# A change to a kernel

A Trainium2 kernel in raw Bass. Each change is traced through the code before it is run; then its result is given, and at the end why.

## The inputs

From the reference program:

~~~python
D_MODEL = 1024
BATCH = 1
SEQ = 256
DEPTH = 2
CHUNK = 64
Q_BLOCK = 128
PLE_DIM = 256
ROPE_THETA = 10000.0
EPS = 1e-6
MLA_HEADS = 8
MLA_NOPE_DIM = 64
MLA_ROPE_DIM = 32
MLA_QK_DIM = MLA_NOPE_DIM + MLA_ROPE_DIM
MLA_V_DIM = 64
MLA_Q_RANK = 256
MLA_KV_RANK = 128
DIFF_HEADS = 4
DIFF_HEAD_DIM = 64
DIFF_V_DIM = 2 * DIFF_HEAD_DIM
MIX_WIDTH = MLA_HEADS * MLA_V_DIM + DIFF_HEADS * DIFF_V_DIM
IN_SPLITS = (MLA_Q_RANK, MLA_KV_RANK, MLA_ROPE_DIM,
             DIFF_HEADS * 2 * DIFF_HEAD_DIM, DIFF_HEADS * 2 * DIFF_HEAD_DIM,
             DIFF_HEADS * DIFF_V_DIM)
IN_WIDTH = sum(IN_SPLITS)
N_GROUPS = 4
EXPERTS_PER_GROUP = 8
TOP_K_IN_GROUP = 2
EXPERT_FF = 256
kernel_name = "hymba_mla_diffattn_hier_moe_ple"
_drawn_inputs = setup_inputs
def setup_inputs(seed: int = 0) -> dict:
    key = jax.random.key(seed)
    ks = iter(jax.random.split(key, 40))
    f32 = jnp.float32
    def nrm(shape, scale):
        return jax.random.normal(next(ks), shape, f32) * scale
    def gain(shape):
        return 1.0 + 0.02 * jax.random.normal(next(ks), shape, f32)
    L, D = DEPTH, D_MODEL
    x = nrm((BATCH, SEQ, D), 1.0)
    p = nrm((DEPTH, BATCH, SEQ, PLE_DIM), 1.0)
    offset = jax.random.randint(next(ks), (BATCH, 1), 0, 64, dtype=jnp.int32) * CHUNK
    positions = (offset + jnp.arange(SEQ, dtype=jnp.int32)[None, :]).astype(jnp.int32)
    G, EP, F = N_GROUPS, EXPERTS_PER_GROUP, EXPERT_FF
    return {
        "x": x,
        "p": p,
        "positions": positions,
        "attn_norm": gain((L, D)),
        "w_in": nrm((L, D, IN_WIDTH), D ** -0.5),
        "q_a_norm": gain((L, MLA_Q_RANK)),
        "w_uq": nrm((L, MLA_Q_RANK, MLA_HEADS * MLA_QK_DIM), MLA_Q_RANK ** -0.5),
        "kv_a_norm": gain((L, MLA_KV_RANK)),
        "w_ukv": nrm((L, MLA_KV_RANK, MLA_HEADS * (MLA_NOPE_DIM + MLA_V_DIM)), MLA_KV_RANK ** -0.5),
        "mla_q_norm": gain((L, MLA_QK_DIM)),
        "mla_k_norm": gain((L, MLA_QK_DIM)),
        "diff_q_norm": gain((L, DIFF_HEAD_DIM)),
        "diff_k_norm": gain((L, DIFF_HEAD_DIM)),
        "lambda_q1": nrm((L, DIFF_HEAD_DIM), 0.1),
        "lambda_k1": nrm((L, DIFF_HEAD_DIM), 0.1),
        "lambda_q2": nrm((L, DIFF_HEAD_DIM), 0.1),
        "lambda_k2": nrm((L, DIFF_HEAD_DIM), 0.1),
        "diff_subln": gain((L, DIFF_V_DIM)),
        "w_out": nrm((L, MIX_WIDTH, D), MIX_WIDTH ** -0.5),
        "ffn_norm": gain((L, D)),
        "w_group": nrm((L, D, G), D ** -0.5),
        "b_group": nrm((L, G), 0.01),
        "w_router": nrm((L, D, G * EP), D ** -0.5),
        "b_router": nrm((L, G * EP), 0.01),
        "w_gate": nrm((L, G, EP, D, F), D ** -0.5),
        "w_up": nrm((L, G, EP, D, F), D ** -0.5),
        "w_down": nrm((L, G, EP, F, D), F ** -0.5),
        "ple_norm": gain((L, D)),
        "w_ple_gate": nrm((L, D, D), D ** -0.5),
        "w_ple_proj": nrm((L, PLE_DIM, D), PLE_DIM ** -0.5),
    }
def setup_inputs(seed=0):
    import zlib
    import numpy as np
    out = dict(_drawn_inputs(seed))
    spreads = {}
    factors = {'q_a_norm': 5.594,
     'kv_a_norm': 3.321,
     'mla_q_norm': 3.603,
     'mla_k_norm': 5.144,
     'b_group': 4.369,
     'b_router': 3.794,
     'ple_norm': 8.0}
    for name, (base, spread) in spreads.items():
        noise = np.random.default_rng([zlib.crc32(name.encode()), seed]).standard_normal(out[name].shape)
        drawn = base * np.exp(spread * noise) if base else spread * noise
        out[name] = __import__('jax').numpy.asarray(drawn.astype(out[name].dtype))
    for name, factor in factors.items():
        out[name] = (out[name] * factor).astype(out[name].dtype)
    return out
~~~

## The kernel

This version passes the check below. Parts that the changes do not touch are left out, as marked.

~~~python
import math
from contextlib import ExitStack
# ... lines 3 to 8 stand in the diff
AX = mybir.AxisListType
ds = bass.ds
P = 128
D = 1024
SEQ = 256
DEPTH = 2
TT = SEQ // P
KD = D // P
CHUNK = 64
EPS = 1e-6
PLE = 256
MH, NOPE, ROPE, MV = 8, 64, 32, 64
MQK = NOPE + ROPE
QR, KVR = 256, 128
DH, DHD = 4, 64
DV = 2 * DHD
MAPS = 2 * DH
SPLITS = [(0, 416), (416, 928), (928, 1440), (1440, 1952)]
NG, NEG, FF = 4, 8, 256
NE = NG * NEG
KF = FF // P
BLK = 64
# ... lines 31 to 39 stand in the diff
C_IOTA = C_MV + CHUNK
C_FM = C_IOTA + NSLOT
# ... lines 42 to 48 stand in the diff
TWO_PI_3 = 2.0 * math.pi - TWO_PI_1 - TWO_PI_2
ROUND = 12582912.0
PI = 3.1415925
def constants():
# ... lines 53 to 61 left out
    c[:, C_IOTA:C_IOTA + NSLOT] = np.arange(NSLOT)
    c[:, C_FM:C_FM + HB] = np.float32(10000.0) ** (-np.arange(0, ROPE, 2, dtype=np.float32) / ROPE)
# ... lines 64 to 72 stand in the diff
        kinds = [("z0", 2), ("z1", 2), ("z2", 2), ("z3", 2), ("uq", 1), ("ukv", 1), ("out0", 2), ("out1", 2)]
        kinds += [(("expert", e), 3) for e in range(NE)]
# ... lines 75 to 94 stand in the diff
T_BANK = (3, 4)
O_BANK = (1, 2)
DISP_BANK = (6, 7, 0, 1, 2, 3, 6, 7)
YT_BANK = (0, 1, 2, 3, 6, 7, 0, 1)
class Stage:
    def __init__(self, sem, n):
        self.sem, self.n = sem, n
    def at(self, layer, k=None):
        return self.sem, layer * self.n + (self.n if k is None else k)
def trunk_kernel(nc, x, p, positions, attn_norm, w_in, q_a_norm, w_uq, kv_a_norm, w_ukv, mla_q_norm,
# ... lines 105 to 107 left out
    with ExitStack() as ctx:
        def sb(name, shape, dt=F32):
            return ctx.enter_context(nc.sbuf_tensor(name, shape, dt))
        def sem(name):
            return ctx.enter_context(nc.semaphore(name))
        def stage(name, n):
            return Stage(sem(name), n)
        ctx.enter_context(nc.allow_non_contiguous_dma(reason="gains with one value per partition"))
        PS = ctx.enter_context(nc.psum_tensor("PS", [P, 8, CB], F32))
        ring = sb("ring", [P, RING * SLOT])
        cst = sb("cst", [P, NCONST])
# ... lines 119 to 131 left out
        g_diff = sb("g_diff", [P, DEPTH, 2, 2, DHD])
        bias = sb("bias", [P, DEPTH, NG + NE])
        w_rt = sb("w_rt", [P, DEPTH, KD, NG + NE])
# ... lines 135 to 141 stand in the diff
        trig_m = sb("trig_m", [P, 2, TT, 2, HB])
        trig_d = sb("trig_d", [P, 2, TT, 2, HD])
# ... lines 144 to 152 left out
        odr = sb("odr", [P, TT * DH])
# ... lines 154 to 160 stand in the diff
            v = area[:, used[0]:used[0] + n]
            used[0] += n
            assert used[0] <= AREA, used[0]
            return v
# ... lines 165 to 170 left out
        rtmp = part(1024)
# ... lines 172 to 186 left out
        ocat = sb("ocat", [P, TT, D])
        ocf = ocat[:, :, :].rearrange("p t n -> p (t n)")
# ... lines 189 to 203 left out
        used[0] = 0
        mTs = part(KD * (NSLOT + BLK)).rearrange("p (k s) -> p k s", k=KD)
        yTs = part(KD * (NSLOT + BLK)).rearrange("p (k s) -> p k s", k=KD)
# ... lines 207 to 231 stand in the diff
        one = {k: sem("one_" + k) for k in ("pow", "posf", "pTc0", "lamp", "lame", "ang", "sin", "trig", "gains")}
# ... lines 233 to 284 left out
        s_ctl = stage("ctl", 1)
# ... lines 286 to 288 left out
        s_Gc = stage("Gc", 1)
        s_disp = stage("disp", KD)
# ... lines 291 to 301 stand in the diff
        s_cmb = stage("cmb", 4)
        s_pp = stage("pp", 4)
        s_gt = stage("gt", 4)
        s_sg = stage("sg", 4)
        s_fin = stage("fin", 4)
        stored = sem("stored")
# ... lines 308 to 317 stand in the diff
            if idx < 4:
                a = 2 * (idx % 2)
# ... lines 320 to 338 stand in the diff
                    src = w_in[layer].rearrange("(p k) n -> p k n", k=KD)[:, :, a:b]
                    dst = slots(item, KD, b - a)
                elif kind == "uq":
                    src = w_uq[layer].rearrange("(p k) n -> p k n", k=2)
                    dst = slots(item, 2, MH * MQK)
                elif kind == "ukv":
                    src = w_ukv[layer]
                    dst = ring[:, s * SLOT:s * SLOT + 1024]
                elif kind[:3] == "out" or kind[:4] == "gate":
                    c = int(kind[-1])
                    w = w_out if kind[:3] == "out" else w_ple_gate
                    src = w[layer].rearrange("(p k) n -> p k n", k=KD)[:, :, c * CB:(c + 1) * CB]
                    dst = slots(item, KD, CB)
                else:
# ... lines 353 to 361 stand in the diff
                        dst = ring[:, s * SLOT:(s + 1) * SLOT]
                    else:
# ... lines 364 to 384 stand in the diff
                    sp.dma_start(out[0, t * P:(t + 1) * P, c * CB:(c + 1) * CB],
                                 h[:, t, c * CB:(c + 1) * CB]).then_inc(stored, 16)
            sp.wait_ge(stored, 16 * 2 * TT)
        @block.gpsimd
        def _(pool):
            chain = [0]
            s_chain = sem_pool
            def link(ins):
                chain[0] += 1
                ins.then_inc(s_chain, 1)
                pool.wait_ge(s_chain, chain[0])
            nc.gpsimd.memset(expo[:, :], -0.5).then_inc(one["pow"], 1)
            pool.wait_ge(one["pow"], 1)
            def root(dst, src, n, wait, done):
                pool.wait_ge(*wait)
                nc.gpsimd.tensor_tensor(dst, src, expo[:, 0:n], ALU.pow).then_inc(done.sem, 1)
            for l in range(DEPTH):
                root(rstd[:, :], mstat[:, :], TT, s_ms.at(l, 1), s_rs)
                pool.wait_ge(one["trig"], 6)
                pool.wait_ge(loaded["small"], 16 * N_SMALL)
# ... lines 405 to 443 left out
                pool.wait_ge(*s_hms.at(l, 5))
# ... lines 445 to 456 stand in the diff
                act.dma_start(dst, src).then_inc(loaded["small"], 16)
            for l in range(DEPTH):
# ... lines 459 to 481 left out
            def square_tiles(l, k):
                for t in range(TT):
                    if t == 0:
                        if k == 0 and l == 0:
                            act.wait_ge(loaded["x"], 32)
# ... lines 487 to 501 left out
            for l in range(DEPTH):
# ... lines 503 to 535 left out
                for t, b in enumerate((2, 4)):
# ... lines 537 to 540 left out
                    dst = junk.rearrange("p (t b h n) -> p t b h n", t=2, b=2, h=4)[:, t]
# ... lines 542 to 546 left out
                for j in range(6):
                    idx = 2 * j + 1
                    act.wait_ge(*s_hT.at(l, idx + 1))
                    rows, dst, gain = hT_dest(l, idx)
# ... lines 551 to 555 left out
                for m in range(16 + 1):
                    if m < 16:
# ... lines 558 to 560 left out
                        kind, hd = (0, m) if m < MAPS else (1, m - MAPS)
# ... lines 562 to 567 left out
                    if m >= 1 and (m - 1) % 2 == 1:
# ... lines 569 to 572 left out
                        act.activation(prT[:, 1, :], PS[:, 4, 0:384], ACT.Copy).then_inc(s_Ts.sem, 1)
# ... lines 574 to 585 left out
                for k in range(1, KD, 2):
                    act.wait_ge(*s_disp.at(l, k + 1))
# ... lines 588 to 600 stand in the diff
                square_tiles(l, 2)
# ... lines 602 to 607 left out
        def _(dve):
            chain = [0]
            def link(ins):
                chain[0] += 1
                ins.then_inc(sem_dve, 1)
# ... lines 613 to 624 stand in the diff
                    for cs in range(2):
                        ins = ts(ang[:, t, cs, :], freq, posf[:, t:t + 1], None, ALU.mult)
# ... lines 627 to 639 left out
                ts(red[:, :, :, :], red[:, :, :, :], PI, -PI, ALU.min, ALU.max).then_inc(one["ang"], 1)
            def rotary_tables():
                dve.wait_ge(one["sin"], 2)
                for dst, a, n in ((trig_m, 0, HB), (trig_d, HB, HD)):
                    cos, sin = trig_raw[:, :, 0, a:a + n], trig_raw[:, :, 1, a:a + n]
                    cp(dst[:, 0], cos.unsqueeze(2).broadcast_to([P, TT, 2, n])).then_inc(one["trig"], 1)
                    ts(dst[:, 1, :, 0, :], sin, -1.0, None, ALU.mult).then_inc(one["trig"], 1)
                    cp(dst[:, 1, :, 1, :], sin).then_inc(one["trig"], 1)
            def gains():
                dve.wait_ge(loaded["small"], 16 * N_SMALL)
                for l in range(DEPTH):
# ... lines 651 to 653 left out
                    for j in range(2):
                        link(tt(lamp[:, j, :], lamv[:, l, 2 * j, :], lamv[:, l, 2 * j + 1, :], ALU.mult))
                        red_(lams[:, l, j:j + 1], lamp[:, j, :], AX.X, ALU.add).then_inc(one["lamp"], 1)
                dve.wait_ge(one["lame"], 1)
# ... lines 658 to 661 left out
            def norm(l, k):
                dve.wait_ge(*s_sq_at(l, k))
                ts(mstat[:, :], ssh[:, :], 1.0 / D, EPS, ALU.mult, ALU.add).then_inc(s_ms.sem, 1)
                dve.wait_ge(*s_rs.at(l, k + 1))
                ts(hn[:, 1, :], h[:, 1, :], rstd[:, 1:2], None, ALU.mult).then_inc(s_hn1.sem, 1)
# ... lines 667 to 672 left out
            def head_ms(w, n):
                ts(ssq[:, w], ssq[:, w], 1.0 / n, EPS, ALU.mult, ALU.add).then_inc(s_hms.sem, 1)
# ... lines 675 to 684 left out
            for l in range(DEPTH):
                norm(l, 0)
# ... lines 687 to 695 stand in the diff
                ts(lms[:, TT:2 * TT], lss[:, TT:2 * TT], 1.0 / KVR, EPS, ALU.mult, ALU.add).then_inc(s_lms.sem, 1)
                link(cp(kr, bank(4, 2)[:, :, QR + KVR:QR + KVR + ROPE]))
                link(tt(krs[:, :, :], kr, kr, ALU.mult))
                red_(sskr[:, :], krs[:, :, :], AX.X, ALU.add).then_inc(s_kr.sem, 1)
# ... lines 700 to 717 left out
                ts(ckvT, PS[:, 5, 0:SEQ], g_ckv[:, l, 0:1], None, ALU.mult).then_inc(s_lTc.sem, 1)
# ... lines 719 to 732 left out
                for t, b in enumerate((6, 0)):
# ... lines 734 to 738 left out
                    dst = qm[:, t, :].rearrange("p (b h n) -> p b h n", b=2, h=4)[:, :, :, NOPE:MQK]
# ... lines 740 to 863 left out
                tt(R["dm"], R["m2"], R["m1"], ALU.subtract).then_inc(s_ra.sem, 1)
# ... lines 865 to 877 left out
                pos = PS[:, 5, 0:TT * NE].rearrange("p (t n) -> p t n", t=TT)
                for oh, t_, s in (("oh1", "t1", "s1"), ("oh2", "t2", "s2")):
                    link(tt(R[t_], R[oh], pos, ALU.mult))
                    link(red_(R[s], R[t_], AX.X, ALU.add))
                for t in range(TT):
                    link(ts(pdis[:, t, :], iota_slot, rt["s1"][:, t, :], None, ALU.is_equal))
# ... lines 884 to 897 stand in the diff
                    to = NE + 2 * NE * ((j + 1) % 2)
# ... lines 899 to 910 stand in the diff
                       ALU.mult).then_inc(s_dv.sem, 1)
                for t in range(TT):
                    ts(GT[:, t, :], iota_slot, rt["s1"][:, t, :], rt["w1"][:, t, :], ALU.is_equal, ALU.mult)
                    link(ts(gtmp[:, t, :], iota_slot, rt["s2"][:, t, :], rt["w2"][:, t, :], ALU.is_equal, ALU.mult))
                tt(GT, GT, gtmp, ALU.add).then_inc(s_GT.sem, 1)
# ... lines 916 to 931 stand in the diff
                for c in range(2):
# ... lines 933 to 948 left out
                dve.sem_inc(s_h.sem, 1)
        @block.tensor
        def _(pe):
            mm = nc.tensor.matmul
            def used():
                pe.drain().then_inc(weights_used, 1)
            def tr(dst, src, rows=P):
                return pe.transpose(dst, src, ident[0:rows, 0:rows] if rows < P else ident)
# ... lines 957 to 964 left out
            def aT_ready(l, n_):
# ... lines 966 to 977 stand in the diff
                transposed_pass(l, 0, hn)
                aT_ready(l, 0)
                for c, b in enumerate((4, 6, 0, 2)):
                    item = ITEM[l, f"z{c}"]
# ... lines 982 to 989 stand in the diff
                                     stop=(k == KD - 1))
# ... lines 991 to 1000 left out
                item = ITEM[l, "uq"]
# ... lines 1002 to 1012 left out
                item = ITEM[l, "ukv"]
# ... lines 1014 to 1101 left out
                for c in range(2):
                    item = ITEM[l, f"out{c}"]
# ... lines 1104 to 1129 left out
                mm(PS[:, 5, 3 * NE:4 * NE], ones, M1, start=False, stop=True).then_inc(s_pos.sem, 1)
                pe.wait_ge(*s_P.at(l))
                for k in range(KD):
                    if k >= 6:
                        pe.wait_ge(*(s_dv if k == 6 else s_da).at(l, 1))
# ... lines 1135 to 1140 stand in the diff
                for s in range(4):
                    for t in range(TT):
# ... lines 1143 to 1183 stand in the diff
                    s, half = j // 2, j % 2
                    for d in range(4):
                        ins = tr(PS[:, YT_BANK[j], d * P:(d + 1) * P], yTs[:, half * 4 + d, s * P:(s + 1) * P])
# ... lines 1187 to 1192 stand in the diff
                            ins = mm(bank(4 + 2 * c + t), G[:, s, t * P:(t + 1) * P], ys[:, s, c * CB:(c + 1) * CB],
# ... lines 1194 to 1198 left out
                item = ITEM[l, "proj"]
                w = slots(item, 2, D)
                arrival(pe, item)
# ... lines 1202 to 1208 stand in the diff
                aT_ready(l, 3)
# ... lines 1210 to 1224 left out
def kernel(**inputs):
# ... lines 1226 to 1231 left out
    for name in _INS:
        a = _np.ascontiguousarray(inputs[name])
        arrays[f"in_{name}"] = a
        args.append(nc.dram_tensor(f"in_{name}", a.shape, _mybir.dt.from_np(a.dtype), kind="ExternalInput").ap())
    const = constants()
    arrays["in_const"] = const
    args.append(nc.dram_tensor("in_const", const.shape, _mybir.dt.float32, kind="ExternalInput").ap())
    args.append(nc.dram_tensor("out_0", (1, SEQ, D), _mybir.dt.float32, kind="ExternalOutput").ap())
# ... lines 1240 to 1242 left out
~~~

## The check

Each version is built for the chip and then run in the instruction-level simulator with its race detector on. The run must end, and the outputs must be finite and agree with the reference within bounds. A version can fail by a data race, a semaphore race, a deadlock, NaN or inf, wrong values, a read of memory that it has not written, or a refusal by the build. The simulator fills memory that was never written with NaN and refuses most reads of bytes that still belong to an earlier tile.

## Change 1, to the kernel above

~~~diff
--- before.py
+++ after.py
@@ -3,6 +3,7 @@
 import concourse.bass as bass
 from concourse import mybir
 F32 = mybir.dt.float32
+F32R = mybir.dt.float32r
 I32 = mybir.dt.int32
 ALU = mybir.AluOpType
 ACT = mybir.ActivationFunctionType
@@ -31,9 +32,14 @@
 NSLOT = 2 * SEQ
 CB = 512
 SLOT = 2048
-EPI = 4
-RING = 3 * EPI
-EXPERT_ITERS = NE // EPI
+REGIONS = 3
+RING = 3 * REGIONS
+CHUNKS = 6
+CH = 3 * SLOT // CHUNKS
+NBUF = 3
+POOL_CHUNKS = (2, 5)
+DVE_CHUNKS = tuple(c for c in range(CHUNKS) if c not in POOL_CHUNKS)
+MAXBLK = NE + NSLOT // BLK
 HB = ROPE // 2
 HD = DHD // 2
 C_ID, C_TRI, C_ONE, C_MU, C_MV = 0, 128, 256, 384, 512
@@ -42,7 +48,10 @@
 C_FD = C_FM + HB
 C_E32 = C_FD + HD
 C_G4 = C_E32 + NE
-NCONST = C_G4 + NG
+C_MOD = C_G4 + NG
+C_J = C_MOD + NE
+C_II = C_J + 1
+NCONST = C_II + P
 INV_2PI = 1.0 / (2.0 * math.pi)
 TWO_PI_1 = 6.28125
 TWO_PI_2 = 2029 / 2.0 ** 20
@@ -64,9 +73,12 @@
     c[:, C_FD:C_FD + HD] = np.float32(10000.0) ** (-np.arange(0, DHD, 2, dtype=np.float32) / DHD)
     c[:, C_E32:C_E32 + NE] = np.arange(NE)
     c[:, C_G4:C_G4 + NG] = np.arange(NG)
+    c[:, C_MOD:C_MOD + NE] = np.arange(NE) % REGIONS
+    c[:, C_J] = np.arange(P)
+    c[:, C_II:C_II + P] = np.tile(np.eye(BLK), (2, 2))
     return c
 def stream_plan():
-    items, pos, used = [], 0, 0
+    items, pos, used = {}, 0, 0
     owner = [0] * RING
     fills = [0] * RING
     for layer in range(DEPTH):
@@ -75,20 +87,23 @@
         kinds += [("proj", 1), ("gate0", 2), ("gate1", 2)]
         for kind, n in kinds:
             expert = isinstance(kind, tuple)
+            if kind == ("expert", 0):
+                pos += -pos % RING
             if not expert and pos % RING + n > RING:
                 pos += RING - pos % RING
             slots = [(pos + j) % RING for j in range(n)]
-            need = max(owner[s] for s in slots)
-            used += 1
+            dense = max([owner[s] for s in slots if not isinstance(owner[s], tuple)], default=0)
+            after = max([owner[s][1] for s in slots if isinstance(owner[s], tuple)], default=None)
+            if not expert:
+                used += 1
             for j, s in enumerate(slots):
-                owner[s] = used
-                if expert or j == 0:
+                owner[s] = kind if expert else used
+                if not expert and j == 0:
                     fills[s] += 1
-            items.append((layer, kind, slots, need, [fills[s] for s in slots], used))
+            items[layer, kind] = (slots, dense, after, [fills[s] for s in slots])
             pos += n
     return items
-ITEMS = stream_plan()
-ITEM = {(i[0], i[1]): i for i in ITEMS}
+ITEM = stream_plan()
 N_SMALL = DEPTH * (3 + DH + 4 + 12 + 4 + 4)
 HT_BANK = (6, 7, 0, 1, 2, 3, 4, 5, 6, 7, 0, 1)
 S_BANK = (5, 6, 7, 0)
@@ -135,7 +150,6 @@
         lams = sb("lams", [P, DEPTH, 2])
         lame = sb("lame", [P, DEPTH, 2])
         neglam = sb("neglam", [P, DEPTH])
-        pT = sb("pT", [P, DEPTH, 2, SEQ])
         posi = sb("posi", [P, TT], I32)
         posf = sb("posf", [P, TT])
         NF = HB + HD
@@ -154,7 +168,7 @@
         mstat = sb("mstat", [P, TT])
         rstd = sb("rstd", [P, TT])
         expo = sb("expo", [P, 32])
-        AREA = 12288
+        AREA = 11904
         area = sb("area", [P, AREA])
         used = [0]
         def part(n, **dims):
@@ -207,25 +221,38 @@
         ys = area[:, 0:4 * D].rearrange("p (s d) -> p s d", s=4)
         pdis = part(TT * NSLOT).rearrange("p (t s) -> p t s", t=TT)
         GT = part(TT * NSLOT).rearrange("p (t s) -> p t s", t=TT)
-        G = part(4 * SEQ).rearrange("p (s t) -> p s t", s=4)
+        G = pdis.rearrange("p t s -> p (t s)").rearrange("p (s t) -> p s t", s=4)
+        GTf = GT.rearrange("p t s -> p (t s)")
+        pin = GTf[:, 0:TT * PLE].rearrange("p (t n) -> p t n", t=TT)
+        pT = GTf[:, TT * PLE:2 * TT * PLE].rearrange("p (k t) -> p k t", k=2)
         gtmp = ocat[:, :, 0:NSLOT]
-        sg = ocat[:, 0, 0:KF * BLK]
-        hb = ocat[:, 1, 0:KF * BLK]
+        gur = ocf[:, 0:CB]
+        yraw = ocf[:, CB:CB + D]
+        sg = ocf[:, CB + D:CB + D + KF * BLK].rearrange("p (k s) -> p k s", k=KF)
+        hb = ocf[:, CB + D + KF * BLK:CB + D + 2 * KF * BLK].rearrange("p (k s) -> p k s", k=KF)
+        w_hi = sb("w_hi", [P, NBUF, CH], F32R)
+        w_lo = sb("w_lo", [P, NBUF, CH], F32R)
+        x_hl = sb("x_hl", [P, KD, 2 * BLK], F32R)
+        h_hl = sb("h_hl", [P, KF, 2 * BLK], F32R)
+        raw = ring[:, :].rearrange("p (r s n) -> p r s n", r=REGIONS, s=3)
         rt = {}
         for name, shape in dict(lg=NG + NE, gmax=1, geq=NG, gc=NG, gi=1, goh=NG, gd=NG, ge=NG, gs=1, gw=1, pen=NG,
                                 ml=NE, m1=1, eq=NE, c1=NE, i1=1, oh1=NE, ml2=NE, m2=1, c2=NE, i2=1, oh2=NE,
                                 dm=1, e2=1, w2=1, w1=1, den=1, M=NE, Mpre=NE, s1=1, s2=1, t1=NE, t2=NE).items():
             rt[name] = sb("rt_" + name, [P, TT, shape])
         Mp = sb("Mp", [P, NE])
-        cnt = sb("cnt", [1, 6, NE])
-        pfx = sb("pfx", [1, 8, NE])
+        cnt = sb("cnt", [P, 4, NE])
+        pfx = sb("pfx", [P, 4, NE])
+        boh = sb("boh", [P, 4, NE])
+        blk4 = sb("blk4", [P, 4])
         carry = sb("carry", [1, 1])
-        ctlf = sb("ctlf", [1, NE, 4])
-        ctl = sb("ctl", [1, NE * 4], I32)
+        ctl = sb("ctl", [4, 1 + P], I32)
+        ctle = sb("ctle", [1, NE + 2], I32)
+        ctlef = sb("ctlef", [1, NE + 2])
         sig = area[:, 4 * D:4 * D + 4 * CB].rearrange("p (j n) -> p j n", j=4)
         prod = area[:, 6 * D:6 * D + 4 * CB].rearrange("p (j n) -> p j n", j=4)
-        pin = rtmp.rearrange("p (l t n) -> p l t n", l=DEPTH, t=TT)
         arrived = [sem(f"arrived{s}") for s in range(RING)]
+        expert_arrived = [sem(f"expert_arrived{r}") for r in range(REGIONS)]
         weights_used = sem("weights_used")
         loaded = {k: sem("loaded_" + k) for k in ("x", "const", "p", "small")}
         sem_pool, sem_dve = sem("pool_order"), sem("dve_order")
@@ -291,11 +318,29 @@
         s_dv = stage("dv", KD // 2)
         s_da = stage("da", KD // 2)
         s_pad = stage("pad", 1)
-        s_gu = sem("gu")
+        s_Gl = stage("Gl", 1)
+        s_pTt = stage("pTt", 1)
+        s_pTc = stage("pTc", 1)
+        s_blkT = stage("blkT", 1)
+        s_blk = stage("blk", 1)
+        s_used = stage("moe_used", 1)
+        expert_ready = sem("expert_ready")
+        region_free = sem("region_free")
+        s_xh = sem("x_hi")
+        s_xl = sem("x_lo")
+        s_hi = sem("w_hi_ready")
+        s_lod = sem("w_lo_dve")
+        s_lop = sem("w_lo_pool")
+        s_ch = sem("chunk_used")
+        s_gue = sem("gu_copied")
+        s_B = sem("gu_turned")
         s_silu = sem("silu")
-        s_hid = sem("hid")
-        s_y = sem("y")
-        s_yc = sem("yc")
+        s_hs = sem("h_steps")
+        s_hl = sem("h_ready")
+        s_C = sem("down")
+        s_ye = sem("y_copied")
+        s_D = sem("y_turned")
+        s_yc = sem("y_placed")
         s_yT = stage("yT", 8)
         s_yv = stage("yv", 4)
         s_ya = stage("ya", 4)
@@ -308,10 +353,10 @@
         def bank(b, n=1):
             return PS[:, b, :] if n == 1 else PS[:, b:b + n, :]
         def slots(item, k, n):
-            s = item[2][0]
+            s = item[0][0]
             return ring[:, s * SLOT:s * SLOT + k * n].rearrange("p (k n) -> p k n", k=k)
         def arrival(eng, item):
-            eng.wait_ge(arrived[item[2][0]], 16 * item[4][0])
+            eng.wait_ge(arrived[item[0][0]], 16 * item[3][0])
         def s_sq_at(l, k):
             return s_sq.at(l, TT * (k + 1))
         def hT_dest(l, idx):
@@ -320,19 +365,33 @@
                 return P, (qTd if idx < 2 else kTd)[:, a:a + 2, :], None
             a = 2 * ((idx - 4) % 4)
             return MQK, (qTm if idx < 8 else kTm)[0:MQK, a:a + 2, :], None if idx < 8 else g_k[:, l:l + 1]
-        def column(first, b):
-            return nc.s_assert_within(first + b * BLK, 0, NSLOT, skip_runtime_bounds_check_because=
-                                      "a block starts at or before the last of the expert's slots")
+        def block_column(eng, j):
+            return eng.value_load(ctl[0:1, ds(j, 1)], min_val=0, max_val=NSLOT)
+        def block_counts(eng):
+            blocks = eng.value_load(ctle[0:1, NE:NE + 1], min_val=NE, max_val=MAXBLK)
+            before = eng.value_load(ctle[0:1, NE + 1:NE + 2], min_val=0, max_val=DEPTH * MAXBLK)
+            return blocks, before
+        def raw_chunk(region, c):
+            if c < 4:
+                return raw[:, ds(region, 1), 0:2, c * 512:(c + 1) * 512].rearrange("p o s n -> p (o s) n")
+            return raw[:, ds(region, 1), 2:3, (c - 4) * CH:(c - 3) * CH].rearrange("p o s n -> p (o s) n")
+        def part_chunk(t, c):
+            v = t[:, c % NBUF, :]
+            return v.rearrange("p (s n) -> p s n", s=2 if c < 4 else 1)
         block = ctx.enter_context(nc.Block())
         @block.sync
         def _(sp):
             for t in range(TT):
                 sp.dma_start(h[:, t, :], x[0, t * P:(t + 1) * P, :]).then_inc(loaded["x"], 16)
             sp.dma_start(cst[:, :], const).then_inc(loaded["const"], 16)
-            def load(item):
-                layer, kind, slot, need, _, _ = item
-                if need:
-                    sp.wait_ge(weights_used, need)
+            def load(layer, kind):
+                item = ITEM[layer, kind]
+                slot, dense, after, _ = item
+                if dense:
+                    sp.wait_ge(weights_used, dense)
+                if after is not None:
+                    sp.wait_ge(s_C, sp.value_load(ctle[0:1, after:after + 1], min_val=1, max_val=999) + 1)
+                    sp.sem_inc(region_free, 1)
                 s = slot[0]
                 if kind[0] == "z":
                     a, b = SPLITS[int(kind[1])]
@@ -353,9 +412,9 @@
                     src = w_ple_proj[layer].rearrange("(p k) n -> p k n", k=2)
                     dst = slots(item, 2, D)
                 sp.dma_start(dst, src).then_inc(arrived[s], 16)
-            def load_expert(layer, e, slot):
+            def load_expert(layer, e, region):
                 for part_, w in enumerate((w_gate, w_up, w_down)):
-                    s = slot[part_]
+                    s = 3 * region + part_
                     if part_ < 2:
                         src = w[layer].rearrange("g e (p k) f -> (g e) p (k f)", k=KD)[ds(e, 1)]
                         src = src.rearrange("o p n -> (o p) n")
@@ -364,21 +423,39 @@
                         src = w[layer].rearrange("g e (k p) d -> (g e) p k d", p=P)[ds(e, 1)]
                         src = src.rearrange("o p k d -> (o p) k d")
                         dst = ring[:, s * SLOT:(s + 1) * SLOT].rearrange("p (k d) -> p k d", k=KF)
-                    sp.dma_start(dst, src).then_inc(arrived[s], 16)
+                    sp.dma_start(dst, src).then_inc(expert_arrived[region], 16)
+            def ready(layer, region, turn):
+                fills = layer * len(range(region, NE, REGIONS)) + 1
+                sp.wait_ge(expert_arrived[region], (turn + fills) * (3 * 16))
+                sp.sem_inc(expert_ready, 1)
+            def next_expert(layer, e, region, turn):
+                over = sp.value_load(ctle[0:1, ds(e - REGIONS, 1)], min_val=1, max_val=999)
+                sp.wait_ge(s_C, over + 1)
+                sp.sem_inc(region_free, 1)
+                load_expert(layer, e, region)
+                before = (region - 1) % REGIONS
+                ready(layer, before, turn - (1 if region == 0 else 0))
             for layer in range(DEPTH):
                 for kind in ("z0", "z1", "z2", "z3", "uq", "ukv", "out0", "out1"):
-                    load(ITEM[layer, kind])
-                first = [ITEM[layer, ("expert", e)] for e in range(EPI)]
-                for e, item in enumerate(first):
-                    if item[3]:
-                        sp.wait_ge(weights_used, item[3])
-                    load_expert(layer, e, item[2])
-                with sp.Fori(1, EXPERT_ITERS) as i:
-                    for u, item in enumerate(first):
-                        sp.wait_ge(weights_used, i * EPI + (item[5] - EPI))
-                        load_expert(layer, i * EPI + u, item[2])
+                    load(layer, kind)
+                for e in range(REGIONS):
+                    dense = ITEM[layer, ("expert", e)][1]
+                    if dense:
+                        sp.wait_ge(weights_used, dense)
+                    load_expert(layer, e, e)
+                for e in range(REGIONS - 1):
+                    ready(layer, e, 0)
+                sp.wait_ge(*s_ctl.at(layer))
+                with sp.Fori(1, NE // REGIONS) as i:
+                    for r in range(REGIONS):
+                        next_expert(layer, i * REGIONS + r, r, i)
+                for e in range(NE // REGIONS * REGIONS, NE):
+                    next_expert(layer, e, e % REGIONS, e // REGIONS)
+                ready(layer, (NE - 1) % REGIONS, (NE - 1) // REGIONS)
+                sp.wait_ge(*s_Gc.at(layer))
+                sp.dma_start(pin, p[layer, 0].rearrange("(t p) n -> p t n", p=P)).then_inc(s_Gl.sem, 16)
                 for kind in ("proj", "gate0", "gate1"):
-                    load(ITEM[layer, kind])
+                    load(layer, kind)
             for t in range(TT):
                 for c in range(2):
                     sp.wait_ge(*s_fin.at(DEPTH - 1, 2 * t + c + 1))
@@ -445,12 +522,18 @@
                 nc.gpsimd.tensor_tensor(odr[:, :], ods[:, :], expo[:, 0:TT * DH], ALU.pow).then_inc(s_hrs.sem, 1)
                 root(rstd[:, :], mstat[:, :], TT, s_ms.at(l, 2), s_rs)
                 nc.gpsimd.memset(mTs[:, :, NSLOT:NSLOT + BLK], 0.0).then_inc(s_pad.sem, 1)
+                pool.wait_ge(*s_ctl.at(l))
+                blocks, before = block_counts(pool)
+                with pool.Fori(0, blocks) as j:
+                    region = pool.value_load(ctl[1:2, ds(j + 1, 1)], min_val=0, max_val=REGIONS - 1)
+                    for n, c in enumerate(POOL_CHUNKS):
+                        pool.wait_ge(s_hi, (before + j) * CHUNKS + (c + 1))
+                        nc.gpsimd.tensor_tensor(part_chunk(w_lo, c), raw_chunk(region, c),
+                                                part_chunk(w_hi, c).bitcast(F32), ALU.subtract).then_inc(s_lop, 1)
                 root(rstd[:, :], mstat[:, :], TT, s_ms.at(l, 3), s_rs)
         @block.scalar
         def _(act):
             act.dma_start(posi[:, :], positions.rearrange("b (t p) -> p (b t)", p=P)).then_inc(loaded["p"], 16)
-            for l in range(DEPTH):
-                act.dma_start(pin[:, l], p[l, 0].rearrange("(t p) n -> p t n", p=P)).then_inc(loaded["p"], 16)
             n = [0]
             def small_load(dst, src):
                 n[0] += 1
@@ -588,13 +671,24 @@
                     act.activation(mTs[:, k, 0:NSLOT], PS[:, DISP_BANK[k], :], ACT.Copy,
                                    scale=g_in[:, l, 2, k:k + 1]).then_inc(s_da.sem, 1)
                 act.wait_ge(*s_ctl.at(l))
-                with act.Fori(0, NE) as e:
-                    nb = act.value_load(ctl[0:1, ds(e * 4 + 1, 1)], min_val=1, max_val=4)
-                    base = act.value_load(ctl[0:1, ds(e * 4 + 2, 1)], min_val=0, max_val=96)
-                    with act.Fori(0, nb) as b:
-                        act.wait_ge(s_gu, base + b + 1)
-                        act.wait_ge(s_hid, base + b)
-                        act.activation(sg, PS[:, 4, 0:KF * BLK], ACT.Silu).then_inc(s_silu, 1)
+                act.wait_ge(*s_dv.at(l))
+                act.wait_ge(*s_pad.at(l))
+                blocks, before = block_counts(act)
+                with act.Fori(0, blocks) as j:
+                    first = block_column(act, j + 1)
+                    region = act.value_load(ctl[1:2, ds(j + 1, 1)], min_val=0, max_val=REGIONS - 1)
+                    expert = act.value_load(ctl[2:3, ds(j + 1, 1)], min_val=1, max_val=NE)
+                    act.wait_ge(s_ch, (before + j) * CHUNKS + 1)
+                    act.activation(x_hl[:, :, 0:BLK], mTs[:, :, ds(first, BLK)], ACT.Copy).then_inc(s_xh, 1)
+                    act.wait_ge(expert_ready, expert + l * NE)
+                    for c in range(CHUNKS):
+                        act.wait_ge(s_ch, (before + j) * CHUNKS + (c + 1))
+                        act.activation(part_chunk(w_hi, c), raw_chunk(region, c), ACT.Copy).then_inc(s_hi, 1)
+                    act.wait_ge(s_ch, (before + j) * CHUNKS + (4 + NBUF))
+                    act.activation(gur, PS[:, 4, :], ACT.Copy).then_inc(s_gue, 1)
+                    act.wait_ge(s_B, before + j + 1)
+                    act.activation(sg, PS[:, 5, :].rearrange("p (q s) -> p q s", q=4)[:, 0:KF, 0:BLK],
+                                   ACT.Silu).then_inc(s_silu, 1)
                 for j in range(4):
                     act.wait_ge(*s_yT.at(l, 2 * j + 2))
                     act.activation(ys[:, j, CB:2 * CB], PS[:, YT_BANK[2 * j + 1], :], ACT.Copy).then_inc(s_ya.sem, 1)
@@ -613,12 +707,16 @@
                 dve.wait_ge(sem_dve, chain[0])
             tt, ts, stt = nc.vector.tensor_tensor, nc.vector.tensor_scalar, nc.vector.scalar_tensor_tensor
             cp, red_ = nc.vector.tensor_copy, nc.vector.tensor_reduce
+            dve.sem_inc(s_ch, NBUF)
+            dve.sem_inc(s_C, 1)
+            dve.sem_inc(s_D, 1)
+            dve.sem_inc(s_yc, 1)
             nc.vector.memset(g_in[0:64, :, 1, :], 1.0)
             nc.vector.memset(g_k[:, :], 1.0)
             link(nc.vector.memset(carry[:, :], 0.0))
             def rotary_angles():
                 dve.wait_ge(loaded["const"], 16)
-                dve.wait_ge(loaded["p"], 16 * (1 + DEPTH))
+                dve.wait_ge(loaded["p"], 16)
                 link(cp(posf[:, :], posi[:, :]))
                 freq = cst[:, C_FM:C_FM + NF]
                 for t in range(TT):
@@ -687,9 +785,7 @@
                 if l == 0:
                     rotary_tables()
                     gains()
-                    dve.wait_ge(one["pTc0"], 1)
-                    cp(pT[:, :, :, :].rearrange("p l k t -> p (l k t)"),
-                       bank(6, 2).rearrange("p b n -> p (b n)")).then_inc(one["gains"], 1)
+                    dve.sem_inc(one["gains"], 1)
                 evac_pass(l, 0)
                 dve.wait_ge(*s_lsq.at(l))
                 ts(lms[:, 0:TT], lss[:, 0:TT], 1.0 / QR, EPS, ALU.mult, ALU.add)
@@ -884,14 +980,13 @@
                     ins = stt(out=pdis[:, t, :], in0=iota_slot, scalar=rt["s2"][:, t, :], in1=pdis[:, t, :],
                               op0=ALU.is_equal, op1=ALU.add)
                 ins.then_inc(s_P.sem, 1)
-                off = PS[0:1, 5, 2 * NE:3 * NE]
-                link(cp(cnt[:, 0, :], PS[0:1, 5, 3 * NE:4 * NE]))
-                link(ts(cnt[:, 1, :], cnt[:, 0, :], BLK + 0.5, 1.0, ALU.is_gt, ALU.add))
-                link(stt(out=cnt[:, 2, :], in0=cnt[:, 0, :], scalar=2 * BLK + 0.5, in1=cnt[:, 1, :], op0=ALU.is_gt, op1=ALU.add))
-                link(stt(out=cnt[:, 3, :], in0=cnt[:, 0, :], scalar=3 * BLK + 0.5, in1=cnt[:, 2, :], op0=ALU.is_gt, op1=ALU.add))
-                blocks = cnt[:, 3, :]
+                off, cnts = PS[:, 5, 2 * NE:3 * NE], PS[:, 5, 3 * NE:4 * NE]
+                link(ts(cnt[:, 0, :], cnts, BLK + 0.5, 1.0, ALU.is_gt, ALU.add))
+                link(stt(out=cnt[:, 1, :], in0=cnts, scalar=2 * BLK + 0.5, in1=cnt[:, 0, :], op0=ALU.is_gt, op1=ALU.add))
+                link(stt(out=cnt[:, 2, :], in0=cnts, scalar=3 * BLK + 0.5, in1=cnt[:, 1, :], op0=ALU.is_gt, op1=ALU.add))
+                per = cnt[:, 2, :]
                 link(nc.vector.memset(pfx[:, :, :], 0.0))
-                link(cp(pfx[:, 1, :], blocks))
+                link(cp(pfx[:, 1, :], per))
                 flat = pfx[:, :, :].rearrange("p a n -> p (a n)")
                 at = NE
                 for j in range(5):
@@ -899,12 +994,26 @@
                     link(tt(flat[:, to:to + NE], flat[:, at:at + NE], flat[:, at - 2 ** j:at + NE - 2 ** j], ALU.add))
                     at = to
                 run = flat[:, at:at + NE]
-                cp(ctlf[:, :, 0], off)
-                cp(ctlf[:, :, 1], blocks)
-                nc.vector.memset(ctlf[:, :, 3], 0.0)
-                link(stt(out=ctlf[:, :, 2], in0=run, scalar=carry[:, 0:1], in1=blocks, op0=ALU.add, op1=ALU.subtract))
-                link(ts(carry[:, :], flat[:, at + NE - 1:at + NE], carry[:, 0:1], None, ALU.add))
-                cp(ctl[:, :], ctlf[:, :, :].rearrange("p e c -> p (e c)")).then_inc(s_ctl.sem, 1)
+                jcol = cst[:, C_J:C_J + 1]
+                link(ts(boh[:, 0, :], run, jcol, None, ALU.is_le))
+                link(red_(blk4[:, 3:4], boh[:, 0, :], AX.X, ALU.add))
+                link(ts(boh[:, 1, :], cst[:, C_E32:C_E32 + NE], blk4[:, 3:4], None, ALU.is_equal))
+                link(tt(boh[:, 2, :], run, per, ALU.subtract))
+                link(stt(out=boh[:, 2, :], in0=boh[:, 2, :], scalar=-float(BLK), in1=off, op0=ALU.mult, op1=ALU.add))
+                link(tt(boh[:, 2, :], boh[:, 2, :], boh[:, 1, :], ALU.mult))
+                link(red_(blk4[:, 0:1], boh[:, 2, :], AX.X, ALU.add))
+                link(stt(out=blk4[:, 0:1], in0=jcol, scalar=float(BLK), in1=blk4[:, 0:1], op0=ALU.mult, op1=ALU.add))
+                link(tt(boh[:, 3, :], boh[:, 1, :], cst[:, C_MOD:C_MOD + NE], ALU.mult))
+                link(red_(blk4[:, 1:2], boh[:, 3, :], AX.X, ALU.add))
+                ts(blk4[:, 2:3], blk4[:, 3:4], 1.0, None, ALU.add).then_inc(s_blk.sem, 1)
+                link(ts(ctlef[:, 0:NE], run[0:1], carry[:, 0:1], None, ALU.add))
+                cp(ctlef[:, NE:NE + 1], run[0:1, NE - 1:NE])
+                link(cp(ctlef[:, NE + 1:NE + 2], carry[:, :]))
+                link(ts(carry[:, :], run[0:1, NE - 1:NE], carry[:, 0:1], None, ALU.add))
+                cp(ctle[:, :], ctlef[:, :])
+                nc.vector.memset(ctl[:, 0:1], 0)
+                dve.wait_ge(*s_blkT.at(l))
+                cp(ctl[:, 1:1 + P], PS[0:4, 5, 4 * NE:4 * NE + P]).then_inc(s_ctl.sem, 1)
                 for k in range(0, KD, 2):
                     dve.wait_ge(*s_disp.at(l, k + 1))
                     ts(mTs[:, k, 0:NSLOT], PS[:, DISP_BANK[k], :], g_in[:, l, 2, k:k + 1], None,
@@ -916,16 +1025,45 @@
                 dve.wait_ge(*s_GTt.at(l))
                 cp(G.rearrange("p s t -> p (s t)"), bank(0, 2).rearrange("p b n -> p (b n)")).then_inc(s_Gc.sem, 1)
                 dve.wait_ge(*s_ctl.at(l))
-                with dve.Fori(0, NE) as e:
-                    first = dve.value_load(ctl[0:1, ds(e * 4, 1)], min_val=0, max_val=NSLOT)
-                    nb = dve.value_load(ctl[0:1, ds(e * 4 + 1, 1)], min_val=1, max_val=4)
-                    base = dve.value_load(ctl[0:1, ds(e * 4 + 2, 1)], min_val=0, max_val=96)
-                    with dve.Fori(0, nb) as b:
-                        dve.wait_ge(s_silu, base + b + 1)
-                        tt(hb, sg, PS[:, 4, KF * BLK:2 * KF * BLK], ALU.mult).then_inc(s_hid, 1)
-                        dve.wait_ge(s_y, base + b + 1)
-                        cp(yTs[:, :, ds(column(first, b), BLK)],
-                           PS[:, 5, :].rearrange("p (k s) -> p k s", k=KD)).then_inc(s_yc, 1)
+                dve.wait_ge(*s_da.at(l))
+                blocks, before = block_counts(dve)
+                def copy_y(at):
+                    dve.wait_ge(s_C, at + 1)
+                    dve.wait_ge(s_D, at + (l + 1))
+                    cp(yraw, bank(6, 2).rearrange("p b n -> p (b n)")).then_inc(s_ye, 1)
+                def place_y(at, j):
+                    col = block_column(dve, j)
+                    dve.wait_ge(s_D, at + (l + 2))
+                    cp(yTs[:, :, ds(col, BLK)],
+                       bank(0, 2).rearrange("p b (k s) -> p (b k) s", s=2 * BLK)[:, :, 0:BLK]).then_inc(s_yc, 1)
+                def low_part(at, region, c):
+                    dve.wait_ge(s_hi, at * CHUNKS + (c + 1))
+                    tt(part_chunk(w_lo, c), raw_chunk(region, c), part_chunk(w_hi, c).bitcast(F32),
+                       ALU.subtract).then_inc(s_lod, 1)
+                with dve.Fori(0, blocks) as j:
+                    at = before + j
+                    first = block_column(dve, j + 1)
+                    region = dve.value_load(ctl[1:2, ds(j + 1, 1)], min_val=0, max_val=REGIONS - 1)
+                    dve.wait_ge(s_xh, at + 1)
+                    tt(x_hl[:, :, BLK:2 * BLK], mTs[:, :, ds(first, BLK)], x_hl[:, :, 0:BLK].bitcast(F32),
+                       ALU.subtract).then_inc(s_xl, 1)
+                    for c in DVE_CHUNKS[0:2]:
+                        low_part(at, region, c)
+                    copy_y(at)
+                    for c in DVE_CHUNKS[2:]:
+                        low_part(at, region, c)
+                    dve.wait_ge(s_silu, at + 1)
+                    tt(hb, sg, PS[:, 5, :].rearrange("p (q s) -> p q s", q=4)[:, KF:2 * KF, 0:BLK],
+                       ALU.mult).then_inc(s_hs, 1)
+                    dve.wait_ge(s_hs, at * 2 + 1)
+                    cp(h_hl[:, :, 0:BLK], hb).then_inc(s_hs, 1)
+                    dve.wait_ge(s_hs, at * 2 + 2)
+                    tt(h_hl[:, :, BLK:2 * BLK], hb, h_hl[:, :, 0:BLK].bitcast(F32), ALU.subtract).then_inc(s_hl, 1)
+                    place_y(at, j)
+                copy_y(before + blocks)
+                place_y(before + blocks, blocks)
+                dve.wait_ge(*s_pTt.at(l))
+                cp(pT.rearrange("p k t -> p (k t)"), PS[:, 5, :]).then_inc(s_pTc.sem, 1)
                 for j in range(4):
                     dve.wait_ge(*s_yT.at(l, 2 * j + 1))
                     cp(ys[:, j, 0:CB], PS[:, YT_BANK[2 * j], :]).then_inc(s_yv.sem, 1)
@@ -966,12 +1104,6 @@
                 pe.wait_ge(*s_aTv.at(l, 2 * n_ + 2))
                 pe.wait_ge(*s_aTs.at(l, 2 * n_ + 2))
             pe.wait_ge(loaded["const"], 16)
-            pe.wait_ge(loaded["p"], 16 * (1 + DEPTH))
-            for l in range(DEPTH):
-                for k in range(2):
-                    for t in range(TT):
-                        ins = tr(PS[:, 6 + l, k * SEQ + t * P:k * SEQ + (t + 1) * P], pin[:, l, t, k::2])
-            ins.then_inc(one["pTc0"], 1)
             for l in range(DEPTH):
                 pe.wait_ge(*s_hn0.at(l, 1))
                 pe.wait_ge(*s_hn1.at(l, 1))
@@ -982,8 +1114,6 @@
                     n = SPLITS[c][1] - SPLITS[c][0]
                     w = slots(item, KD, n)
                     arrival(pe, item)
-                    if c == 1 and l == 0:
-                        pe.wait_ge(one["gains"], 1)
                     for t in range(TT):
                         for k in range(KD):
                             ins = mm(PS[:, b + t, 0:n], aT[:, k, t * P:(t + 1) * P], w[:, k, :], start=(k == 0),
@@ -1135,6 +1265,8 @@
                     for t in range(TT):
                         ins = mm(bank(DISP_BANK[k]), hn[:, t, k::KD], pdis[:, t, :], start=(t == 0), stop=(t == TT - 1))
                     ins.then_inc(s_disp.sem, 1)
+                pe.wait_ge(*s_blk.at(l))
+                tr(PS[0:4, 5, 4 * NE:4 * NE + P], blk4[:, :]).then_inc(s_blkT.sem, 1)
                 pe.wait_ge(*s_GT.at(l))
                 pe.wait_ge(*s_dv.at(l))
                 pe.wait_ge(*s_da.at(l))
@@ -1143,41 +1275,55 @@
                         c = (s % 2) * SEQ + t * P
                         ins = tr(PS[:, s // 2, c:c + P], GT[:, t, s * P:(s + 1) * P])
                 ins.then_inc(s_GTt.sem, 1)
-                pe.wait_ge(*s_pad.at(l))
                 pe.wait_ge(*s_ctl.at(l))
-                first = [ITEM[l, ("expert", e)] for e in range(EPI)]
-                with pe.Fori(0, EXPERT_ITERS) as i:
-                    for u, item in enumerate(first):
-                        s0, s1, s2 = item[2]
-                        wg = ring[:, s0 * SLOT:(s0 + 1) * SLOT].rearrange("p (k f) -> p k f", k=KD)
-                        wu = ring[:, s1 * SLOT:(s1 + 1) * SLOT].rearrange("p (k f) -> p k f", k=KD)
-                        wd = ring[:, s2 * SLOT:(s2 + 1) * SLOT].rearrange("p (k d) -> p k d", k=KF)
-                        at = (i * EPI + u) * 4
-                        off = pe.value_load(ctl[0:1, ds(at, 1)], min_val=0, max_val=NSLOT)
-                        nb = pe.value_load(ctl[0:1, ds(at + 1, 1)], min_val=1, max_val=4)
-                        base = pe.value_load(ctl[0:1, ds(at + 2, 1)], min_val=0, max_val=96)
-                        with pe.Fori(0, nb) as b:
-                            for part_ in range(2):
-                                pe.wait_ge(arrived[item[2][part_]], i * 16 + 16 * item[4][part_])
-                            for q in range(2 * KF):
-                                w = (wg, wu)[q // KF]
-                                for k in range(KD):
-                                    ins = mm(PS[:, 4, q * BLK:(q + 1) * BLK], w[:, k, (q % KF) * P:(q % KF + 1) * P],
-                                             mTs[:, k, ds(column(off, b), BLK)], start=(k == 0), stop=(k == KD - 1))
-                            ins.then_inc(s_gu, 1)
-                            pe.wait_ge(s_hid, base + b + 1)
-                            pe.wait_ge(s_yc, base + b)
-                            pe.wait_ge(arrived[item[2][2]], i * 16 + 16 * item[4][2])
-                            for d in range(KD):
-                                for k in range(KF):
-                                    ins = mm(PS[:, 5, d * BLK:(d + 1) * BLK], wd[:, k, d * P:(d + 1) * P],
-                                             hb[:, k * BLK:(k + 1) * BLK], start=(k == 0), stop=(k == KF - 1))
-                            ins.then_inc(s_y, 1)
-                        used()
                 pe.wait_ge(*s_Gc.at(l))
-                last = pe.value_load(ctl[0:1, 4 * NE - 2:4 * NE - 1], min_val=0, max_val=96)
-                nlast = pe.value_load(ctl[0:1, 4 * NE - 3:4 * NE - 2], min_val=1, max_val=4)
-                pe.wait_ge(s_yc, last + nlast)
+                blocks, before = block_counts(pe)
+                def chunk(at, c):
+                    if c in POOL_CHUNKS:
+                        pe.wait_ge(s_lop, at * len(POOL_CHUNKS) + (POOL_CHUNKS.index(c) + 1))
+                    else:
+                        pe.wait_ge(s_lod, at * len(DVE_CHUNKS) + (DVE_CHUNKS.index(c) + 1))
+                    for n in range(2):
+                        for half, w in enumerate((w_hi, w_lo)):
+                            if c < 4:
+                                v = w[:, c % NBUF, :].rearrange("p (s k f) -> p s k f", s=2, k=2)[:, :, n, :]
+                                ins = mm(PS[:, 4, :], x_hl[:, 2 * c + n, :], v, start=(c == 0 and n == 0 and half == 0),
+                                         stop=(c == 3 and n == 1 and half == 1))
+                            else:
+                                v = w[:, c % NBUF, n * CB:(n + 1) * CB]
+                                ins = mm(PS[:, 6 + n, :], h_hl[:, c - 4, :], v, start=(c == 4 and half == 0),
+                                         stop=(c == 5 and half == 1))
+                    ins.then_inc(s_ch, 1)
+                    return ins
+                pair = cst[:, C_II:C_II + P]
+                def turn_y(at):
+                    pe.wait_ge(s_ye, at + (l + 1))
+                    pe.wait_ge(s_yc, at + (l + 1))
+                    for d in range(KD):
+                        ins = mm(PS[:, d // 4, d % 4 * P:(d % 4 + 1) * P], yraw[:, d * P:(d + 1) * P], pair,
+                                 start=True, stop=True)
+                    ins.then_inc(s_D, 1)
+                with pe.Fori(0, blocks) as j:
+                    at = before + j
+                    pe.wait_ge(s_xl, at + 1)
+                    for c in range(4):
+                        chunk(at, c)
+                    pe.wait_ge(s_gue, at + 1)
+                    for q in range(2 * KF):
+                        ins = mm(PS[:, 5, q * P:(q + 1) * P], gur[:, q * P:(q + 1) * P], pair, start=True, stop=True)
+                    ins.then_inc(s_B, 1)
+                    turn_y(at)
+                    pe.wait_ge(s_hl, at + 1)
+                    for c in range(4, 6):
+                        ins = chunk(at, c)
+                    pe.drain().then_inc(s_C, 1)
+                turn_y(before + blocks)
+                pe.wait_ge(s_Gl.sem, 16 * (l + 1))
+                for k in range(2):
+                    for t in range(TT):
+                        ins = tr(PS[:, 5, k * SEQ + t * P:k * SEQ + (t + 1) * P], pin[:, t, k::2])
+                ins.then_inc(s_pTt.sem, 1)
+                pe.wait_ge(s_yc, before + blocks + (l + 2))
                 for j in range(8):
                     if j >= 6:
                         pe.wait_ge(*(s_yv if j == 6 else s_ya).at(l, 1))
@@ -1187,6 +1333,7 @@
                     ins.then_inc(s_yT.sem, 1)
                 pe.wait_ge(*s_yv.at(l))
                 pe.wait_ge(*s_ya.at(l))
+                pe.wait_ge(*s_pTc.at(l))
                 for c in range(2):
                     for t in range(TT):
                         for s in range(4):
@@ -1202,7 +1349,7 @@
                 for t in range(TT):
                     for c in range(2):
                         for k in range(2):
-                            ins = mm(bank(4 + 2 * t + c), pT[:, l, k, t * P:(t + 1) * P], w[:, k, c * CB:(c + 1) * CB],
+                            ins = mm(bank(4 + 2 * t + c), pT[:, k, t * P:(t + 1) * P], w[:, k, c * CB:(c + 1) * CB],
                                      start=(k == 0), stop=(k == 1))
                         ins.then_inc(s_pp.sem, 1)
                 used()
~~~

### Trace

1. Hunks in order.
- F32R, REGIONS=3 and RING=9; six chunks of CH=1024 in NBUF=3 buffers; Pool takes chunks 2 and 5.
- Constants C_MOD, C_J, C_II.
- `stream_plan`: experts start at a multiple of 9 and leave `used`; items are keyed by (layer, kind).
- `pT` and `pin` move into GT, and G into pdis; AREA becomes 11904.
- `gur`, `yraw`, `sg`, `hb` lie in ocat; new tiles `w_hi`, `w_lo`, `x_hl`, `h_hl`; `ctl` is [4,129] and `ctle` [1,34].
- New semaphores s_ch, s_C, s_D, s_hi, s_lod, s_lop and others.
- SP loads by region. Pool, ACT, DVE and PE each get a block loop. The early pT transposes are removed, and with them a PE wait on `gains`.

2. Ring plan by hand. Layer 0: z0 to z3 take slots 0-7, uq 8, ukv 0, out0 1-2, out1 3-4, pos=14. Expert 0 moves to pos 18, slot 0, so expert e sits at 3*(e%3). After 32 experts pos=114: proj slot 6, gate0 7-8, gate1 0-1. Layer 1: z0 2-3, z1 4-5, z2 6-7, z3 moves to 0-1, uq 2, ukv 3, out0 4-5, out1 6-7, pos=134, and the experts start at 135. Both layers match `3 * region`. `after` is 29 for proj and gate0, 30 for gate1, 31 for layer 1's z0 and z1, and each covers the last expert in those slots.

3. SP counts. `Fori(1, 10)` gives e=3..29, then 30 and 31. At e=3 it waits for expert 0's blocks, loads region 0, then calls `ready` for region 2, turn 0: (0+1)*48. Readies: 2+29+1=32, which matches `expert + l*NE`. In layer 1, regions 0, 1 and 2 add 11, 11 and 10 earlier fills, as `len(range(...))` says. Three DMAs share one semaphore, but only the full 48 is awaited, and the next fill is issued only after s_C, which is past that `ready`. An early partial count cannot satisfy the wait.

4. Block table. pfx with 4 rows: j=0 reads rows 1 and 0 and writes row 3; j=1 writes row 1 from rows 3 and 2; j=4 ends in row 3. Rows 0 and 2 stay zero, so the prefix is right. Partition j counts `run <= j`, which is its expert. The column is off-64*(run-per)+64j. At most 32+8=40 blocks, equal to MAXBLK. Columns reach NSLOT, plus 64 = 576, the width of mTs and yTs. `off` is now read on all partitions; its writer is left out, though the counts matmul printed beside it writes `PS[:, 5, ...]`.

5. Does PE's transpose into bank 5 meet a DVE read there? `s_blk` comes after the linked reads of off and cnts. DVE then reads PSUM only after `s_blkT`. All four columns of blk4 are written before it. The transposed rows 0, 1 and 2 hold column, region and expert+1, and the loads of `first`, `region` and `expert` index j+1. Closed by `pe.wait_ge(*s_blk.at(l))`.

6. Chunk buffers. s_ch starts at 3. For chunk g ACT waits g+1, so g-2 chunks are complete, that is, chunk g-3 has been consumed. Block 0: c=0,1,2 pass at 3; c=3 needs chunk 0. Block 1, c=0 needs 7, so 4 are done. The same wait frees x_hl, whose last use is chunk 3 of the block before. w_lo writers wait s_hi, hence on the same release. s_lod advances 4 and s_lop 2 per block, matching PE's indices. DVE's start increment precedes PE's first one through s_xl, so no wait can be met by the wrong one.

7. Deadlock question, block at. ACT's c5 needs chunk 2 of the block; PE gets there with DVE's parts 0 and 1, issued before `copy_y(at)`, and Pool's part 2, without DVE's part 3. DVE's part 3 stands behind `copy_y(at)`, which wants s_C at+1 (previous block) and s_D at+l+1 (previous turn). PE then waits s_gue, turns into bank 5, and `turn_y` waits s_ye at+l+1, just supplied, and s_yc at+l+1 from the previous placement. DVE's place waits s_D at+l+2, issued before PE waits s_hl. No cycle. Layer 1 starts with s_D = s_yc = 1+before+1, which fits the l terms.

8. First and last trips. At j=0 yraw copies banks 6 and 7, which hold dispatch results and are finite; ACT's read of 7 is ordered by `dve.wait_ge(*s_da.at(l))`. The junk goes to columns 0..63 through ctl[0,0]=0, and block 0 with offset 0 overwrites it at j=1. Tails spilling into the next expert are overwritten in block order. After the loop `place_y(before+blocks, blocks)` uses the last block's column. The final s_yc is 1+before+blocks+l+1, exactly what PE waits for.

9. PSUM. Bank 4: PE's next chunk 0 follows s_gue. Bank 5: ACT reads the gate half, DVE waits s_silu before the up half, PE rewrites only past s_hl. Banks 6 and 7: chunk 4 follows s_ye. Banks 0 and 1: the first turn follows s_Gc. The pin transposes into bank 5 come after all of these, and the output matmuls wait s_pTc. Per bank, accumulation start is set once, at c=0,n=0,half=0, or per n at c=4. No two open groups share a bank.

10. Arithmetic. Stationary x_hl has 64 high and 64 low columns, so gur's rows r and r+64 are summed by the tiled identity. The moving 512 columns are 256 gate plus 256 up, and k=2c+n agrees with `x_hl[:, 2 * c + n]`. Down: k=c-4, halves n into banks 6+n. High plus low parts recover precision if the F32R write rounds; the Trainium skill does not say how it does. Pool touches only SBUF, as the PSUM page (PSUM — Partial Sum Buffer) demands.

11. Aliases. ocf: gur 0-511, yraw 512-1535, sg 1536-1663, hb 1664-1791. gtmp's readers finish before s_GT, which PE waits. pin overwrites GT only after s_Gc, which follows the transposes. G over pdis follows s_GTt, later than all dispatch matmuls. hb and h_hl rewrites are held by `copy_y`'s s_C wait.

12. Space. Ring -24576, w_hi and w_lo +24576, x_hl and h_hl +5120, pT -4096, AREA -1536, constants +644, small tiles roughly -500: no growth. The expert part needs 11264 of 11904; the attention parts are partly unseen.

13. `dve.sem_inc(one["gains"], 1)` is not attached to an engine instruction, and the PSUM page warns that such an increment is no completion signal. The gain writes precede the wait on `lame`, which is met only after later DVE reductions complete. Only the four omitted lines after it remain open. PE's removed wait guarded banks 6 and 7 against a copy that no longer exists.

14. Weighing. No printed line yields a fault. Remaining risks are `rearrange("p o s n -> p (o s) n")` on a sliced view with o=1, and the tail of `gains`. The riskiest new access is ACT's rewrite of `w_hi` under three readers, closed by `act.wait_ge(s_ch, (before + j) * CHUNKS + (c + 1))`. The forecast is a pass.

Verdict before the run: it passes the check (chance of passing: 80 in 100).

### Result

The version deadlocked.

~~~text
DeadlockException: Deadlock detected!
simulate(): machine quiescent with 35 timeline(s) still parked — deadlock:
  core 0 I-1005: parked on SemWait { wait: SyncWait { sync_type: semaphore, id: 185, ant_name: Some("disp"), wait_mode: sem_ge_imm, wait_value: Some(8), wait_reg: None }, receive_overhead_ns: 8 }
  core 0 I-2040: parked on SemWait { wait: SyncWait { sync_type: semaphore, id: 192, ant_name: Some("blkT"), wait_mode: sem_ge_imm, wait_value: Some(1), wait_reg: None }, receive_overhead_ns: 7 }
  core 0 I-3489: parked on SemWait { wait: SyncWait { sync_type: semaphore, id: 186, ant_name: Some("dv"), wait_mode: sem_ge_imm, wait_value: Some(1), wait_reg: None }, receive_overhead_ns: 29 }
[cut]
~~~

## Trying a fix

The message shows a ring of waits in layer 0. `disp` >= 8 is ACT's dispatch copy k=7, `blkT` >= 1 is DVE's new wait, and `dv` >= 1 is PE's wait at k=6; the rest of the list is cut. PE has issued six dispatch products and needs bank 6 back from DVE's k=0 copy. DVE stands in front of that copy at `dve.wait_ge(*s_blkT.at(l))`, and PE increments `s_blkT` only after all eight products. The change set this off by putting that wait before DVE's `for k in range(0, KD, 2)`. A repair can let DVE free bank 6 before it needs the transpose. Moving the wait and the `ctl` copy behind that loop does so and leaves PE's order alone; no consumer of `s_ctl` is needed to finish the dispatch. The other printed waits show no such inversion.

~~~diff
--- before.py
+++ after.py
@@ -1013,10 +1013,10 @@
                 cp(ctle[:, :], ctlef[:, :])
                 nc.vector.memset(ctl[:, 0:1], 0)
-                dve.wait_ge(*s_blkT.at(l))
-                cp(ctl[:, 1:1 + P], PS[0:4, 5, 4 * NE:4 * NE + P]).then_inc(s_ctl.sem, 1)
                 for k in range(0, KD, 2):
                     dve.wait_ge(*s_disp.at(l, k + 1))
                     ts(mTs[:, k, 0:NSLOT], PS[:, DISP_BANK[k], :], g_in[:, l, 2, k:k + 1], None,
                        ALU.mult).then_inc(s_dv.sem, 1)
+                dve.wait_ge(*s_blkT.at(l))
+                cp(ctl[:, 1:1 + P], PS[0:4, 5, 4 * NE:4 * NE + P]).then_inc(s_ctl.sem, 1)
                 for t in range(TT):
                     ts(GT[:, t, :], iota_slot, rt["s1"][:, t, :], rt["w1"][:, t, :], ALU.is_equal, ALU.mult)
~~~

DVE now copies k=0 as soon as its product exists, so PE passes k=6, finishes the dispatch and transposes `blk4`, for which `s_blk` is already given. DVE then writes `ctl` and goes on to GT. Counts and space are unchanged, and bank 5 holds the transposed rows until they are copied. The block loops have not run yet, so a fault there may have been hidden; their counts balance on paper. Chance of passing: 77 in 100.

The patched version failed with a data race.

~~~text
RaceCondition: Single-core race (core 0)
READ(area) without proper synchronization with prior op WRITE(area) which is Activation instruction #150, but this READ is only synchronized with Activation instructions through #149.
Prior Instruction I-1001 : ACT Activation wait:S[disp]>=4 out=[dt.float32@area_set+1728:[[11904, 128], [1, 512]]] in=[dt.float32@PS_set+512:[[4096, 128], [1, 512]], 0, dt.float32@g_in_set+19:[[64, 128], [1, 1]], 0] func=ActivationFunctionType.Copy  update:S[da]++1
Current Instruction I-1088 : ACT Activation out=[dt.float32r@x_hl_set:[[1024, 128], [128, 8], [1, 64]]] in=[dt.float32@area_set:R[Activation_tmp_1086][[11904, 128], [576, 8], [1, 64]], 0, 1, 0] func=ActivationFunctionType.Copy  update:S[x_hi]++1
~~~

### A second try, on top of the first

The deadlock is gone: the run passes the dispatch and reaches ACT's first block, so the first cause held and another fault shows. Prior instruction I-1001 is ACT's copy for k=3: its `disp` wait is 4 and its offset 1728 is 3*576. I-1088 is ACT's copy of `mTs` into `x_hl`, reading all eight k. "Through #149" fits k=1, the only `s_da` count PE has waited for before `s_blkT`; DVE's `s_ctl` hands that on. The change made ACT a reader of columns it writes itself, yet gave it waits for `s_dv` and `s_pad` only, and program order does not order a read after its own engine's write. ACT has to wait for its full `s_da` count. DVE has that wait already, and its own even columns come back through ACT's `s_dv` wait. Step 8 covered only DVE's side.

~~~diff
--- before.py
+++ after.py
@@ -673,4 +673,5 @@
                 act.wait_ge(*s_ctl.at(l))
                 act.wait_ge(*s_dv.at(l))
+                act.wait_ge(*s_da.at(l))
                 act.wait_ge(*s_pad.at(l))
                 blocks, before = block_counts(act)
~~~

`s_da` reaches its full count when ACT's four odd copies complete, all issued before the wait, so it cannot block and it orders every odd column before the read. No count or space changes. The other same-engine reads in the loops, `hb`, `h_hl` and `x_hl`, have their own waits or come back through PE. The loops, the arithmetic in F32R and layer 1 are still unrun, which is the remaining risk. Chance of passing: 73 in 100.

The patched version passed the check.

The run bears out both causes, the cycle of waits and the missing wait for ACT's own copies, and the patched version ends with right values in the simulator; it was not run on a chip. The two hunks together cure the faults and undo nothing. Given up is an early `ctl`: its copy now follows all of DVE's evacuations, and SP, Pool, ACT and PE wait on it. Moving PE's `s_blk` wait and transpose ahead of k=6 would also break the cycle. Try 2 counts `x_hl` among "same-engine reads", but ACT writes its high half and DVE reads it, behind `s_xh`.

## Why change 1 failed

The deciding rule of the deadlock is that each engine takes its waits in program order. PE's wait for bank 6 also stands in the passing kernel. There `ctl` was computed on DVE from `ctlf`, with no wait on PE between the read of `off` and the evacuation loop. A chip would hang too (not run): the semaphores never reach their values, the unsatisfiable waits named in the Trainium skill's "Debugging Trainium Hangs".

The second fault rests on another rule: an engine that reads back its own writes needs a wait or an explicit drain that orders their completion before the read, for example a wait on their own count or one through another engine that has waited for it. The Trainium skill's page "VectorE: DVE Perf Modes" reports stale reads without a semaphore for consecutive DVE operations and for a ScalarE accumulator output used as the next operation's scale. Before the change PE was the printed reader of `mTs` in the expert loop, and it waited for the full `s_dv` and `s_da` counts before the GT transposes.

The trace in hindsight. Step 5 noted "DVE then reads PSUM only after `s_blkT`" and closed on `pe.wait_ge(*s_blk.at(l))`, which shows only that PE waits for DVE. It never asked what PE must pass to reach the transpose, nor what DVE postpones while waiting. The printed `if k >= 6:` beside the evacuation loop below the new DVE wait showed the cycle. Step 7 tested for deadlock only inside the block loop.

Step 14's "No printed line yields a fault" was therefore false. Step 8 noted an `s_da` wait on DVE and did not ask the same of ACT, which the change had made a reader of `mTs`; the checker objected to that once the deadlock was gone. The counts of s_ch, s_ye, s_D and s_yc in steps 6 to 8 stand, and the patched version ran through them in both layers.

To carry over. When a change makes one engine wait for a result of another, list every wait the producer must pass before that result, and check that none of them is fed, directly or through a third engine, by instructions the consumer issues after its new wait. When it gives an engine a new read, check the waits for that engine's own writes too.
